# A change to a kernel

A Trainium2 kernel in raw Bass. Each change is traced through the code before it is run; then its result is given, and at the end why.

## The inputs

From the reference program:

~~~python
D_MODEL = 1024
BATCH = 1
SEQ = 512
DEPTH = 2
N_MIXERS = 2
POOL_WINDOWS = (2, 4, 8, 16)
N_POOL_GROUPS = len(POOL_WINDOWS)
POOL_GROUP_DIM = D_MODEL // N_POOL_GROUPS
HEAD_DIM = 64
N_HEADS = D_MODEL // HEAD_DIM
DIL_CONFIGS = ((128, 1), (512, 4), (2048, 16))
N_DIL_GROUPS = len(DIL_CONFIGS)
ATTN_WIDTH = N_HEADS * HEAD_DIM
QKV_WIDTH = N_DIL_GROUPS * 3 * ATTN_WIDTH
D_FF = 2816
MACARON_WEIGHT = 0.5
ALPHA = (2.0 * DEPTH) ** 0.25
BETA = (8.0 * DEPTH) ** -0.25
LN_EPS = 1e-5
MASK_VALUE = -1e30
RET_HEADS = 4
RET_DK = 64
RET_DV = 128
RET_CHUNK = 128
RET_THETA = 10000.0
DSA_HEADS = 8
DSA_KV_HEADS = 2
DSA_DH = 64
DSA_ROT = DSA_DH // 4
ROPE_THETA = 500000.0
IDX_HEADS = 4
IDX_DH = 64
IDX_ROT = IDX_DH // 4
TOPK_MAX = 256
Q_BLOCK = 128
GLA_HEADS = 4
GLA_DK = 64
GLA_DV = 128
GLA_RANK = 16
GLA_TAU = 16.0
GLA_CHUNK = 64
N_BRANCH = 3
RMS_EPS = 1e-6
RET_W = RET_HEADS * RET_DV
DSA_W = DSA_HEADS * DSA_DH
GLA_W = GLA_HEADS * GLA_DV
_drawn_inputs = setup_inputs
def setup_inputs(seed=0):
    out = dict(first_inputs(seed))
    for name, value in second_inputs(seed + 1).items():
        if name != "x":
            out[name + "_2"] = value
    return out
def setup_inputs(seed=0):
    import zlib
    import numpy as np
    out = dict(_drawn_inputs(seed))
    spreads = {}
    factors = {'pre_norm_2': 5.792,
     'post_norm_2': 8.0,
     'gla_w_lr_2': 8.0,
     'gla_b_lr_2': 49.888,
     'w_br_dsa_2': 4.236}
    for name, (base, spread) in spreads.items():
        noise = np.random.default_rng([zlib.crc32(name.encode()), seed]).standard_normal(out[name].shape)
        drawn = base * np.exp(spread * noise) if base else spread * noise
        out[name] = jnp.asarray(drawn.astype(out[name].dtype))
    for name, factor in factors.items():
        out[name] = (out[name] * factor).astype(out[name].dtype)
    return out
~~~

## The kernel

This version passes the check below. Parts that the changes do not touch are left out, as marked.

~~~python
from contextlib import ExitStack, contextmanager
import numpy as np
import concourse.bass as bass
from concourse import mybir
from concourse.alu_op_type import AluOpType as ALU
ACT = mybir.ActivationFunctionType
AX = mybir.AxisListType
F32 = mybir.dt.float32
F32R = mybir.dt.float32r
I32 = mybir.dt.int32
U8 = mybir.dt.uint8
P = 128
# ... lines 13 to 98 left out
def rolled(eng, count, raised):
    with eng.Fori(0, count) as i:
        before = {}
        for s, per in raised.items():
            before[s] = (s.made, s.rolled)
            s.rolled = i * per if s.rolled is None else s.rolled + i * per
        yield i
    for s, per in raised.items():
        made, outer = before[s]
# ... lines 108 to 110 left out
HALF = T // 2
# ... lines 112 to 116 left out
POOL_TILES = tuple(2 * g + m for g in POOL_ORDER for m in range(2))
# ... lines 118 to 142 left out
class Stage:
    def __init__(self, kind, index, per, base, chunk0):
        self.kind, self.index, self.per, self.base, self.chunk0 = kind, index, per, base, chunk0
# ... lines 146 to 162 left out
class Kernel:
    def __init__(self, nc, dram, stages, ctx):
# ... lines 165 to 176 left out
        self.ones = sb("ones", [P, P])
# ... lines 178 to 190 left out
        self.ps = ctx.enter_context(nc.psum_tensor("ps", [P, 8, T], F32))
# ... lines 192 to 207 left out
    def plan(self, stages):
        self.stages, self.segments, chunk = [], [], 0
        base = dict(PRIMED)
        for kind, index in stages:
            per, segs = self.describe(kind)(index)
            self.stages.append(Stage(kind, index, per, dict(base), chunk))
            self.stages[-1].index_in_kind = sum(o.kind == kind for o in self.stages) - 1
# ... lines 215 to 222 left out
    def describe(self, kind):
        return dict(start=self.stage_start, ffn=self.stage_ffn, pool=self.stage_pool, attn=self.stage_attn,
                    mixer=self.stage_mixer, end=self.stage_end)[kind]
    def allocate(self):
        kinds = {s.kind for s in self.stages}
        self.mixes = "mixer" in kinds
        for kind, make in (("ffn", self.memory_ffn), ("pool", self.memory_pool), ("attn", self.memory_attn),
                           ("mixer", self.memory_mixer)):
            if kind in kinds:
# ... lines 232 to 287 left out
    def arrival(self, pe, c, k):
        quarter = lambda t: -(-4 * (t + 1) // k) - 1
        def before(t):
            if t == 0 or quarter(t) > quarter(t - 1):
                self.wait_chunk(pe, c, quarter(t))
        return before
    def product(self, pe, slot, k, width, c0, out, xs, start=True, stop=True, before=None, count=True, t0=0, order=None):
        xh, xl = xs
        order = order or range(k)
        for t in order:
            if before:
                before(t)
# ... lines 300 to 314 left out
        return [(self.ln[:], d["ln"].rearrange("p (a u k) -> p a u k", a=2, u=6)),
                (self.identity[:], d["const_identity"]),
                (self.pool_scale[:], d["pool_scale"]),
                (self.slopes[:], d["const_slopes"].to_broadcast([P, 3 * HEADS])),
                (self.norms[:, 0], d["pre_norm_2"].rearrange("p (l k) -> p l k", l=DEPTH)),
                (self.norms[:, 1], d["post_norm_2"].rearrange("p (l k) -> p l k", l=DEPTH)),
                (self.ada_b[:], d["ada_b_2"].rearrange("p (l n) -> p l n", l=DEPTH)),
                (self.lr_b[:], d["gla_b_lr_2"].rearrange("p (l n) -> p l n", l=DEPTH)),
                (self.c_act[:], d["c_2"])]
    def wait_consts(self, eng):
        eng.wait_ge(self.consts_in, 16 * len(self.consts()))
    def act_start(self, act, st):
        act.sem_inc(self.s["gate_act"].sem, PRIMED["gate_act"])
        act.dma_start(self.x[:], self.dram["x_t"].rearrange("(k p) t -> p k t", p=P)).then_inc(self.x_in, 16)
        for dst, src in self.consts():
            act.dma_start(dst, src).then_inc(self.consts_in, 16)
        act.wait_ge(self.setup, 7)
        act.wait_ge(self.x_in, 16)
        for h in range(2):
            for k in range(KT):
                self.s["xh_ready"].up(self.nc.scalar.activation(self.half(self.xh[:, k], h), self.half(self.x[:, k], h), ACT.Copy))
        self.wait_consts(act)
        self.act_then(act, self.nc.scalar.activation(self.c_act[:], self.c_act[:], ACT.Silu))
    def dve_start(self, dve, st):
        nc, s = self.nc, self.s
        for n in ("hid", "hid_lo", "z_ready"):
            dve.sem_inc(s[n].sem, PRIMED[n])
        nc.vector.memset(self.zero[:], 0.0).then_inc(self.setup, 1)
        nc.vector.memset(self.ones[:], 1.0 / D).then_inc(self.setup, 1)
        for i, v in enumerate((LN_EPS, 4 * LN_EPS, RMS_EPS, np.pi / 2, 4 * RMS_EPS)):
            nc.vector.memset(self.eps[:, i:i + 1], v).then_inc(self.setup, 1)
        dve.wait_ge(self.x_in, 16)
        for h in range(2):
            for k in range(KT):
                low, full, high = (self.half(a[:, k], h) for a in (self.xl, self.x, self.xh))
                dve.wait_ge(s["xh_ready"].sem, st.at("xh_ready", KT * h + k + 1))
                s["acts"].up(nc.vector.tensor_tensor(low, full, high.bitcast(F32), ALU.subtract))
        self.wait_consts(dve)
    def pe_start(self, pe, st):
        pe.sem_inc(self.s["acc"].sem, PRIMED["acc"])
        pe.wait_ge(self.setup, 7)
        self.wait_consts(pe)
    def pool_start(self, pool, st):
        pool.sem_inc(self.s["w_lo"].sem, PRIMED["w_lo"])
    @staticmethod
    def half(ap, h, residue=False):
        if residue:
            return ap.rearrange("q (r p) -> q r p", r=4)[:, :, 64 * h:64 * h + 64]
        return ap[:, HALF * h:HALF * (h + 1)]
    TAIL_BANK, OFF_BANK, VAR_BANK = (6, 2), (4, 6), (5, 7)
    def shift_bank(self, st):
        return 0 if st.kind == "ffn" else 4
    @staticmethod
    def residual(st):
        return 2 * ALPHA if st.kind == "ffn" else ALPHA
    def off(self, h):
        return self.ps[:, self.OFF_BANK[h], 0:HALF]
    def var(self, h):
        return self.ps[:, self.VAR_BANK[h], 0:HALF]
    def rstd(self, h):
        return self.ps[:, self.VAR_BANK[h], HALF:T]
    def tail_square(self, m, h):
        return self.half(self.sq[:, m % 2], h)
    def pe_shift(self, pe, st):
        s = self.s
        pe.wait_ge(s["zsum_ready"].sem, st.at("zsum_ready", 1))
        s["mean_ready"].up(self.nc.tensor.matmul(self.ps[:, self.shift_bank(st)], self.ones[:], self.zsum[:], start=True, stop=True))
    def pe_half_sums(self, pe, st, h, parts=(0, 1, 2)):
        s = self.s
        for what in range(2):
            out, signal = ((self.off(h), "off_ready"), (self.var(h), "var_part"))[what]
            for n in parts:
                if n == 0:
                    pe.wait_ge(s["sums_ready"].sem, st.at("sums_ready", what + 1))
                    part = self.half((self.zsum, self.std)[what], h)
                else:
                    name = ("z_ready", "sq_ready")[what]
                    pe.wait_ge(s[name].sem, st.at(name, WHOLE + 2 * h + n))
                    part = self.tail_square(n - 1, h) if what else self.half(self.x[:, WHOLE + n - 1], h)
                mm = self.nc.tensor.matmul(out, self.ones[:], part, start=n == 0, stop=n == 2)
# ... lines 395 to 400 stand in the diff
        for h in range(2):
            for step in range(2 * KT):
                for n in range(2):
                    k = step - (self.LAG, KT)[h] * n
# ... lines 405 to 410 stand in the diff
                    if h == 0 and k % 2 == 0:
                        self.wait_chunk(pe, c + n, k // 2)
                    xh, xl = (self.half(a[:, k], h, residue) for a in (self.xh, self.xl))
                    for m in range(2):
                        out = self.half(self.ps[:, 2 * n + m], h, residue)
                        w = slice(k * 256 + m * P, k * 256 + m * P + P)
                        for q, (a, b) in enumerate(((self.wh, xh), (self.wh, xl), (self.wl, xh))):
                            mm = self.nc.tensor.matmul(out, a[:, (c + n) % 2, w], b, start=k == 0 and q == 0, stop=k == KT - 1 and q == 2)
                        if h == 1 and k == KT - 1:
                            s["acc"].up(mm)
                if h == 0 and step == 2 and before.kind != "start":
                    self.pe_half_sums(pe, before, 1)
    def pe_last(self, pe, st, chunks, xs, residue=False, sums=None):
        s = self.s
        xh, xl = xs
        at = 0
        sums = sums or self.pe_half_sums
        for n, (c, k, ready) in enumerate(chunks):
            last = n == len(chunks) - 1
            self.wait_chunk(pe, c)
            if ready:
                ready()
            for m, h in (((0, 0), (1, 0), (0, 1), (1, 1)) if last else ((0, 0), (0, 1), (1, 0), (1, 1))):
                if n == 0 and (m, h) == (0, 0) and "z_ready" in st.per:
                    pe.wait_ge(s["z_ready"].sem, st.at("z_ready", 4))
                out = self.tail_out(h, m, residue)
                for t in range(k):
                    if last and t == 3 and m != h:
                        sums(pe, st, 0, (2,) if h else (0, 1))
                    w = slice(t * 256 + m * P, t * 256 + m * P + P)
                    for q, (a, b) in enumerate(((self.wh, xh), (self.wh, xl), (self.wl, xh))):
                        mm = self.nc.tensor.matmul(out, a[:, c % 2, w], self.half(b(at + t), h, residue),
                                                   start=n == 0 and t == 0 and q == 0, stop=last and t == k - 1 and q == 2)
                if last and h == 0:
                    s["tail_mm"].up(mm)
                if h == 1:
                    s["acc"].up(mm)
            at += k
    def tail_out(self, h, m, residue=False):
        out = self.ps[:, self.TAIL_BANK[h] + m, 0:HALF]
        return out.rearrange("q (r p) -> q r p", r=4) if residue else out
    def dve_norm_sums(self, dve, st, ev, out_done, residue=False):
        nc, s = self.nc, self.s
        for m in range(2):
            ev(m)
        self.wait_complete(dve, st, KT - 1)
        dve.wait_ge(s["z_ready"].sem, st.at("z_ready", 2))
        s["zsum_ready"].up(nc.vector.tensor_tensor(self.zsum[:], self.x[:, 0], self.x[:, 1], ALU.add))
        dve.wait_ge(s["mean_ready"].sem, st.at("mean_ready", 1))
        mean = self.ps[:, self.shift_bank(st)]
        for m in (*range(2, KT), 0, 1):
            s["shifted"].up(nc.vector.scalar_tensor_tensor(self.x[:, m], mean, -4 / self.residual(st) if m >= 2 else -4.0, self.x[:, m], ALU.mult, ALU.add))
        steps = {}
        def sums(n, src, m):
            out = (self.zsum, self.std)[n]
            if m > 1:
                dve.wait_ge(s["dve_step"].sem, steps[n])
            ins = nc.vector.tensor_tensor(out, src[:, 0] if m == 1 else out, src[:, m], ALU.add)
            if m == WHOLE - 1:
                s["sums_ready"].up(ins)
            else:
                steps[n] = s["dve_step"].up(ins)
        def squared(m):
            dve.wait_ge(s["sq_ready"].sem, st.at("sq_ready", m + 1))
            sums(1, self.squares, m)
        dve.wait_ge(s["shifted"].sem, st.at("shifted", KT))
        sums(0, self.x, 1)
        for m in range(2, WHOLE):
            ev(m)
            if m > 2:
                squared(m - 2)
            dve.wait_ge(s["z_ready"].sem, st.at("z_ready", m + 1))
            sums(0, self.x, m)
        squared(WHOLE - 2)
        squared(WHOLE - 1)
        self.dve_norm(dve, st, lambda m, h: self.dve_tail(dve, st, m, h, out_done, residue))
    def wait_complete(self, dve, st, m):
        if st.per["x_ready"] >= KT:
            dve.wait_ge(self.s["x_ready"].sem, st.at("x_ready", m + 1))
    def dve_tail(self, dve, st, m, h, out_done, residue):
# ... lines 491 to 498 left out
        s["z_ready"].up(self.nc.vector.scalar_tensor_tensor(x, x, self.residual(st), self.tail_out(h, m, residue), ALU.mult, ALU.add))
    def splits(self, kind, index):
        return (kind, index) != ("ffn", 2 * DEPTH - 1)
    def act_complete(self, act, st):
        norm = self.stages[self.stages.index(st) - 1]
        if norm.kind == "start":
            return
        u = self.ln_of(norm.kind, norm.index)[0]
# ... lines 507 to 509 left out
    def act_norm(self, act, st):
        nc, s = self.nc, self.s
        u, eps = self.ln_of(st.kind, st.index)
# ... lines 513 to 517 left out
                    act.wait_ge(s["z_ready"].sem, st.at("z_ready", m + 1))
                out, src = self.squares[:, m], self.x[:, m]
            else:
                act.wait_ge(s["z_ready"].sem, st.at("z_ready", WHOLE + 2 * h + m + 1))
# ... lines 522 to 538 left out
        def tile(m, h):
            act.wait_ge(s["t_ready"].sem, st.at("t_ready", KT * h + m + 1))
            bias = self.ln[:, 1, u, m:m + 1]
            if self.splits(st.kind, st.index):
                hi, full, _ = self.split_views(st, m, h)
# ... lines 544 to 550 left out
        splits = self.splits(st.kind, st.index)
        self.act_then(act, nc.scalar.activation(self.eps[:, 5:6], self.ones[:, 0:1], ACT.Ln if splits else ACT.Sqrt))
# ... lines 553 to 584 left out
    def split_views(self, st, m, h):
        residue = (st.kind, st.index) == self.BEFORE_ATTN
# ... lines 587 to 589 left out
    def dve_norm(self, dve, st, tail):
        nc, s = self.nc, self.s
        splits = self.splits(st.kind, st.index)
        u = self.ln_of(st.kind, st.index)[0]
# ... lines 594 to 600 left out
                dve.wait_ge(s["z_ready"].sem, st.at("z_ready", WHOLE + 2 * h + m - WHOLE + 1))
            x = self.half(self.x[:, m], h)
            s["centred"].up(nc.vector.tensor_tensor(x, x, self.off(h), ALU.subtract))
        def scale(m, h):
            if m == 0:
                dve.wait_ge(s["std_ready"].sem, st.at("std_ready", h + 1))
            dve.wait_ge(s["centred"].sem, st.at("centred", KT * h + m + 1))
            x = self.half(self.x[:, m], h)
            s["t_ready"].up(nc.vector.scalar_tensor_tensor(x, x, self.ln[:, 0, u, m:m + 1], self.rstd(h), ALU.mult, ALU.mult))
        def low(m, h):
            if not splits:
                return
            dve.wait_ge(s["xh_ready"].sem, st.at("xh_ready", KT * h + m + 1))
            high, full, lo = self.split_views(st, m, h)
            s["acts"].up(nc.vector.scalar_tensor_tensor(lo, full, self.ln[:, 1, u, m:m + 1], high.bitcast(F32), ALU.add, ALU.subtract))
        def invert(h):
            dve.wait_ge(s["logs"].sem, st.at("logs", h + 1))
            s["std_ready"].up(nc.vector.reciprocal(self.rstd(h), self.half(self.zsum, h)))
        tail(0, 0)
        tail(1, 0)
        variance(0)
        if splits:
            for m in range(KT):
                centre(m, 0)
            for m in range(KT):
                scale(m, 0)
                if m:
                    low(m - 1, 0)
                if m == 1:
                    tail(0, 1)
                    tail(1, 1)
                if m == 5:
                    variance(1)
                if m > 5:
                    centre(2 * m - 12, 1)
                    centre(2 * m - 11, 1)
            low(KT - 1, 0)
            for m in range(4, KT):
                centre(m, 1)
            for m in range(KT):
                scale(m, 1)
                if m:
                    low(m - 1, 1)
            low(KT - 1, 1)
            return
        enter = self.stages[self.stages.index(st) + 1]
        def square(m, h):
            dve.wait_ge(s["x_ready"].sem, st.at("x_ready", KT + KT * h + m + 1))
            x = self.half(self.x[:, m], h)
            s["e_sq"].up(nc.vector.tensor_tensor(self.half(self.squares[:, m], h), x, x, ALU.mult))
        def tiles(h):
            for m in range(KT + 2):
                if m < KT:
                    scale(m, h)
                if m >= 2:
                    square(m - 2, h)
                if (m, h) == (1, 0):
                    tail(0, 1)
                    tail(1, 1)
                if (m, h) == (5, 0):
                    variance(1)
        centre(0, 0)
        centre(1, 0)
        invert(0)
        for m in range(2, KT):
            centre(m, 0)
        tiles(0)
        for m in range(KT):
            centre(m, 1)
        invert(1)
        dve.wait_ge(s["mod_ready"].sem, 2)
        self.dve_entry_invert(dve, enter, 0)
        self.dve_entry_tiles(dve, enter, 0)
        tiles(1)
        self.dve_entry_invert(dve, enter, 1)
        self.dve_entry_tiles(dve, enter, 1)
    ENTRY_BANK, IDX_K_BANK = (3, 4), 6
    def entry_mean(self, h):
        return self.ps[:, self.ENTRY_BANK[h], 0:HALF]
    def entry_std(self, h):
        return self.ps[:, self.ENTRY_BANK[h], HALF:T]
    def pe_entry(self, pe, st):
        s, c = self.s, st.chunk0
# ... lines 684 to 694 stand in the diff
                for n, width in ((0, 256), (1, P)):
                    k = step - self.LAG * n
                    if not 0 <= k < KT:
                        continue
                    if n == 0:
                        pe.wait_ge(s["acts"].sem, st.at("acts", KT * h + k + 1))
                    if h == 0 and k % 2 == 0:
                        self.wait_chunk(pe, c + n, k // 2)
                    xh, xl = (self.half(a[:, k], h) for a in (self.xh, self.xl))
                    for m in range(width // P):
                        out = self.half(self.ps[:, self.IDX_K_BANK if n else m], h)
                        w = slice(k * width + m * P, k * width + m * P + P)
                        for q, (a, b) in enumerate(((self.wh, xh), (self.wh, xl), (self.wl, xh))):
                            mm = self.nc.tensor.matmul(out, a[:, (c + n) % 2, w], b, start=k == 0 and q == 0, stop=k == KT - 1 and q == 2)
                        if h == 1 and k == KT - 1:
                            s["acc"].up(mm)
    def act_entry_root(self, act, st, h):
        s = self.s
        act.wait_ge(s["e_var"].sem, st.at("e_var", h + 1))
        s["e_root"].up(self.nc.scalar.activation(self.half(self.zsum, h), self.entry_mean(h), ACT.Sqrt, bias=self.eps[:, 2:3]))
    def act_entry_high(self, act, st, m, h):
        s = self.s
        act.wait_ge(s["e_scaled"].sem, st.at("e_scaled", KT * h + m + 1))
        s["xh_ready"].up(self.nc.scalar.activation(self.half(self.xh[:, m], h), self.half(self.mx_h[:, m], h), ACT.Identity,
                                                   bias=self.mod[:, st.index, m:m + 1]))
    def dve_entry_invert(self, dve, st, h):
        s = self.s
        dve.wait_ge(s["e_root"].sem, st.at("e_root", h + 1))
        s["e_std"].up(self.nc.vector.reciprocal(self.entry_std(h), self.half(self.zsum, h)))
    def dve_entry_tiles(self, dve, st, h):
        nc, s, n = self.nc, self.s, st.index
        def low(m):
            dve.wait_ge(s["xh_ready"].sem, st.at("xh_ready", KT * h + m + 1))
            s["acts"].up(nc.vector.scalar_tensor_tensor(self.half(self.xl[:, m], h), self.half(self.mx_h[:, m], h), self.mod[:, n, m:m + 1],
                                                        self.half(self.xh[:, m], h).bitcast(F32), ALU.add, ALU.subtract))
        dve.wait_ge(s["e_std"].sem, st.at("e_std", h + 1))
        for m in range(KT):
            s["e_scaled"].up(nc.vector.scalar_tensor_tensor(self.half(self.mx_h[:, m], h), self.half(self.x[:, m], h), self.mod[:, n, KT + m:KT + m + 1],
                                                            self.entry_std(h), ALU.mult, ALU.mult))
            if m:
                low(m - 1)
        low(KT - 1)
    EXIT_BANK = (4, 5)
    def exit_mean(self, h):
        return self.ps[:, self.EXIT_BANK[h], 0:HALF]
    def exit_std(self, h):
        return self.ps[:, self.EXIT_BANK[h], HALF:T]
    def pe_exit_sums(self, pe, st, h, parts=(0, 1, 2)):
        s = self.s
        for n in parts:
            if n == 0:
                pe.wait_ge(s["o_sum"].sem, st.at("o_sum", 1))
                part = self.half(self.std, h)
            else:
                pe.wait_ge(s["o_sq"].sem, st.at("o_sq", WHOLE + 2 * h + n))
                part = self.tail_square(n - 1, h)
            mm = self.nc.tensor.matmul(self.exit_mean(h), self.ones[:], part, start=n == 0, stop=n == 2)
        if n == 2:
            s["o_var"].up(mm)
    def act_exit(self, act, st):
        nc, s = self.nc, self.s
        enter = self.stages[self.stages.index(st) + 1]
        def tail_square(m, h):
            act.wait_ge(s["o_ev"].sem, st.at("o_ev", 2 * h + m + 1))
            s["o_sq"].up(nc.scalar.activation(self.tail_square(m, h), self.half(self.mx_o[:, WHOLE + m], h), ACT.Square))
        def root(h):
            act.wait_ge(s["o_var"].sem, st.at("o_var", h + 1))
            s["o_root"].up(nc.scalar.activation(self.half(self.zsum, h), self.exit_mean(h), ACT.Sqrt, bias=self.eps[:, 2:3]))
        def entry_square(m, h):
            act.wait_ge(s["x_out"].sem, st.at("x_out", KT * h + m + 1))
            s["e_sq"].up(nc.scalar.activation(self.half(self.squares[:, m], h), self.half(self.x[:, m], h), ACT.Square))
        for m in range(WHOLE):
            act.wait_ge(s["acc"].sem, self.acc(self.chunk_of(st, "out", m // 2), m % 2))
            t = s["lin_ev"].up(nc.scalar.activation(self.mx_o[:, m], self.ps[:, m % 2], ACT.Copy, scale=0.5))
            act.wait_ge(s["lin_ev"].sem, t)
            if m >= 2:
                act.wait_ge(s["o_add"].sem, st.at("o_add", max(1, m - 2)))
            s["o_sq"].up(nc.scalar.activation(self.sq[:, m % 2], self.mx_o[:, m], ACT.Square))
        self.act_then(act, nc.scalar.activation(self.eps[:, 5:6], self.ones[:, 0:1], ACT.Sqrt))
        act.wait_ge(s["o_sum"].sem, st.at("o_sum", 1))
        tail_square(0, 0)
        tail_square(1, 0)
        root(0)
        if enter.kind == "end":
# ... lines 779 to 797 left out
    def dve_exit(self, dve, st):
# ... lines 799 to 832 left out
        if enter.kind == "end":
# ... lines 834 to 863 left out
    def pe_ffn(self, pe, st):
        s, c0, ps = self.s, st.chunk0, self.ps
# ... lines 866 to 869 left out
        with rolled(pe, FT // 2 - 1, {s["acc"]: 4, **({s["ada_mm"]: 1} if ada else {})}) as i:
            for part, (c, freed) in enumerate(((c0 + 2, "gate_act"), (c0 + 3, "hid_lo"))):
                for m in range(2):
                    pe.wait_ge(s[freed].sem, st.at(freed, m + 1) + 2 * i)
                    self.product(pe, c % 2, KT, 256, m * P, ps[:, 2 * part + m], self.x_parts(),
                                 before=self.arrival(pe, c + 2 * i, KT) if m == 0 else None)
# ... lines 876 to 892 left out
                        pe.wait_ge(s["z_ready"].sem, st.at("z_ready", n - 3))
# ... lines 894 to 901 left out
        if not self.splits(st.kind, st.index):
# ... lines 903 to 948 left out
            s["z_ready"].up(nc.vector.scalar_tensor_tensor(self.x[:, m], self.x[:, m], 2 * ALPHA,
                                                           self.ps[:, 4 + m % 4], ALU.mult, ALU.add))
# ... lines 951 to 954 left out
    def ln_of(kind, n):
        return {"ffn": [(0, 1), (2, 1), (3, 1), (5, 1)], "pool": [(1, 0)], "attn": [(4, 0)]}[kind][n]
# ... lines 957 to 962 left out
    def pe_out(self, pe, st, c1, xs, before=None, residue=False):
        for pair in range(3):
            self.wait_chunk(pe, c1 + pair)
            for m in range(2):
                n = 2 * pair + m
                if n >= 4:
                    pe.wait_ge(self.s["z_ready"].sem, st.at("z_ready", n - 3))
                self.product(pe, (c1 + pair) % 2, KT, 256, m * P, self.ps[:, n % 4], xs, before=before if n == 0 else None)
# ... lines 971 to 991 left out
    def pe_pool(self, pe, st):
        s, ps = self.s, self.ps
        self.pe_first(pe, st)
        for j in range(2, GROUPS):
            c = st.chunk0 + j
            for m in range(2):
                self.product(pe, c % 2, KT, 256, m * P, ps[:, 2 * j + m], self.x_parts(),
                             before=self.arrival(pe, c, KT) if m == 0 else None)
# ... lines 1000 to 1009 left out
        self.pe_out(pe, st, st.chunk0 + GROUPS + 1, ((lambda t: self.y_h[:, t]), (lambda t: self.y_l[:, t])),
                    before=lambda t: pe.wait_ge(s["y_lo"].sem, st.at("y_lo", POOL_TILES.index(t) + 1)))
    def act_pool(self, act, st):
        nc, s, ps = self.nc, self.s, self.ps
# ... lines 1014 to 1046 left out
        nc, s, ps = self.nc, self.s, self.ps
# ... lines 1048 to 1089 left out
            s["z_ready"].up(nc.vector.scalar_tensor_tensor(self.x[:, m], self.x[:, m], ALPHA, ps[:, m % 4], ALU.mult, ALU.add))
# ... lines 1091 to 1117 left out
        nc, s, ps = self.nc, self.s, self.ps
# ... lines 1119 to 1140 left out
        nc, s, ps = self.nc, self.s, self.ps
# ... lines 1142 to 1157 left out
        nc, s, ps = self.nc, self.s, self.ps
# ... lines 1159 to 1217 left out
    def pe_attn_half(self, pe, st, quad, j, m):
# ... lines 1219 to 1228 left out
        if j % 3 < 2:
            self.product(pe, c % 2, KT, 256, m * P, self.ps[:, m], self.x_parts(), before=arrive)
        else:
            self.values(pe, c % 2, 256, 0, 256, m, *self.x_tiles(), before=arrive)
    def pe_attn(self, pe, st):
# ... lines 1234 to 1257 left out
        self.pe_out(pe, st, st.chunk0 + 9 * QUADS, ((lambda t: self.at_oh[:, t]), (lambda t: self.at_ol[:, t])),
                    before=lambda t: pe.wait_ge(s["o_lo"].sem, st.at("o_lo", t + 1)), residue=True)
    def values(self, pe, slot, stride, c0, width, m, xh, xl, before=None):
        for r in (2 * m, 2 * m + 1):
            out = self.ps[:, m, (r % 2) * 256:(r % 2) * 256 + width]
            for t in range(KT):
                if before and r == 2 * m:
                    before(t)
# ... lines 1266 to 1310 left out
        nc, s, ps = self.nc, self.s, self.ps
# ... lines 1312 to 1344 left out
            s["z_ready"].up(nc.vector.scalar_tensor_tensor(x, x, ALPHA, ps[:, m % 4].rearrange("q (r p) -> q r p", r=4), ALU.mult, ALU.add))
        self.dve_norm_sums(dve, st, ev, lambda m: self.acc(c1 + 3, m), True)
    @staticmethod
    def tables_of(stage):
        if stage.kind == "mixer":
            return 0 if stage.index_in_kind else 7
        return dict(pool=1, attn=3).get(stage.kind, 0)
# ... lines 1352 to 1378 left out
    def pe_ada(self, pe, j, bank):
        s = self.s
        pe.wait_ge(s["ada_mul"].sem, KT * j + KT)
        for m in range(ADA_GROUP // P):
            mm = self.nc.tensor.matmul(self.ps[:, bank, m:m + 1], self.sq[:, 0, m * P:(m + 1) * P], self.ones[:, 0:1], start=True, stop=True)
        s["ada_mm"].up(mm)
    def dve_ada_out(self, dve, j, bank):
# ... lines 1386 to 1388 left out
        s["ada_out"].up(self.nc.vector.scalar_tensor_tensor(mod, self.ps[:, bank, 0:n], float(D), b, ALU.mult, ALU.add))
# ... lines 1390 to 1433 left out
        def at(name, slot, shape, dt=F32):
# ... lines 1435 to 1459 left out
    def chunk_of(self, st, name, at=0):
# ... lines 1461 to 1487 left out
    def pe_project_pieces(self, pe, st, name, at=0, before=None):
# ... lines 1489 to 1547 left out
    def pe_project(self, pe, st, name, mp=0, at=0, before=None, halves=(0, 1), between=None):
        c = self.chunk_of(st, name, at)
        self.wait_chunk(pe, c)
        for m in halves:
            self.wait_bank(pe, st, self.lin(name) + 2 * mp + m)
            self.product(pe, c % 2, KT, P if name == "idx_k" else 256, m * P, self.ps[:, m], self.x_parts(), before=before if m == 0 else None)
# ... lines 1554 to 1572 left out
        s, ps = self.s, self.ps[:, m]
# ... lines 1574 to 1621 left out
    def dve_fill(self, dve, st):
        for name in FILL[FILL.index("gla_a"):]:
# ... lines 1624 to 1638 left out
            elif name != "lr":
                for _ in range(2 if name == "gla_a" else 4):
# ... lines 1641 to 1675 left out
    def dve_rope(self, dve, st, name):
        nc, s = self.nc, self.s
        n = self.ROPE_ORDER.index(name)
        buf, table, _ = self.rope_tile(name)
# ... lines 1680 to 1726 left out
        both = self.ps[:, 6:8, 0:width]
# ... lines 1728 to 1731 left out
        width, at = (qt + 1) * P, self.SCORE_AT[qt]
# ... lines 1733 to 1745 left out
    def dve_choose_rounds(self, dve, qt, rounds):
        v = self.nc.vector
        score = self.score[:, self.SCORE_AT[qt]:self.SCORE_AT[qt] + (qt + 1) * P]
        for _ in range(rounds):
# ... lines 1750 to 1868 left out
    def pe_head(self, pe, st, n):
# ... lines 1870 to 1875 left out
        s["hvar"].up(self.nc.tensor.matmul(self.ps[:, self.var_bank(n)], self.ones[:], self.sq[:, n % 2], start=True, stop=True))
# ... lines 1877 to 1927 left out
        nc, s, ps = self.nc, self.s, self.ps
# ... lines 1929 to 1942 left out
        for n, (j, i, w, at) in enumerate(todo):
# ... lines 1944 to 1963 left out
    def act_across(self, act, st, tt, l):
        nc, s = self.nc, self.s
        for hh in range(2):
# ... lines 1967 to 1969 left out
            bank = self.level_bank(tt, l, hh)
            parts = [((0, P), (0, P)), ((5 * P, 6 * P), (P, 2 * P))] if l == 7 else [((P, 5 * P), (0, 4 * P))]
            for (a, b), (c, d) in parts:
                ins = nc.scalar.activation(self.so[:, hh, a:b], self.ps[:, bank, c:d], ACT.Copy)
# ... lines 1974 to 2009 left out
        nc, s, ps = self.nc, self.s, self.ps
# ... lines 2011 to 2025 left out
    def pe_mixer(self, pe, st):
        s, ps = self.s, self.ps
# ... lines 2028 to 2039 left out
        for _ in range(3):
# ... lines 2041 to 2048 left out
        for _ in range(9):
# ... lines 2050 to 2100 left out
        for mp in range(3):
            self.pe_project(pe, st, "out", mp=mp, at=mp, before=self.x_tile(pe, st, 3 * KT) if mp == 0 else None)
# ... lines 2103 to 2105 left out
        if enter.kind == "mixer":
# ... lines 2107 to 2111 left out
        s, ps, name = self.s, self.ps, "mix_gla"
# ... lines 2113 to 2140 left out
    def act_mixer(self, act, st):
        nc, s, ps = self.nc, self.s, self.ps
# ... lines 2143 to 2154 left out
        for _ in range(3):
# ... lines 2156 to 2160 left out
        for _ in range(9):
# ... lines 2162 to 2248 left out
        nc, s, ps = self.nc, self.s, self.ps
# ... lines 2250 to 2349 left out
    def sp_end(self, sp, st):
        dst = self.dram["out_t"].rearrange("(k p) t -> p k t", p=P)
        for h in range(2):
            for m in range(0, KT, 2):
                sp.wait_ge(self.s["x_out"].sem, st.at("x_out", KT * (h - 2) + m + 2))
                sp.dma_start(dst[:, m:m + 2, HALF * h:HALF * (h + 1)], self.x[:, m:m + 2, HALF * h:HALF * (h + 1)]).then_inc(self.out_done, 16)
        sp.wait_ge(self.out_done, 16 * KT)
    def walk(self, eng, programs):
        for st in self.stages:
            if st.kind in programs:
                programs[st.kind](eng, st)
# ... lines 2361 to 2364 left out
    def programs(self, block):
        @block.sync
        def _(sp):
# ... lines 2368 to 2370 left out
        def _(pool):
# ... lines 2372 to 2374 left out
        def _(pe):
# ... lines 2376 to 2378 left out
        def _(act):
# ... lines 2380 to 2382 left out
        def _(dve):
# ... lines 2384 to 2408 left out
def kernel(**inputs):
# ... lines 2410 to 2413 left out
    dram = {n[3:]: nc.dram_tensor(n, a.shape, mybir.dt.from_np(a.dtype), kind="ExternalInput").ap() for n, a in given.items()}
    dram["out_t"] = nc.dram_tensor("out_t", (D, T), F32, kind="ExternalOutput").ap()
# ... lines 2416 to 2418 left out
~~~

## The check

Each version is built for the chip and then run in the instruction-level simulator with its race detector on. The run must end, and the outputs must be finite and agree with the reference within bounds. A version can fail by a data race, a semaphore race, a deadlock, NaN or inf, wrong values, a read of memory that it has not written, or a refusal by the build. The simulator fills memory that was never written with NaN and refuses most reads of bytes that still belong to an earlier tile.

## Change 1, to the kernel above

~~~diff
--- before.py
+++ after.py
@@ -395,6 +395,10 @@
             if n == 2:
                 s[signal].up(mm)
     LAG = 2
+    def pe_spin(self, bank, at, n):
+        out = self.ps[:, bank, at:at + P]
+        for _ in range(n):
+            self.nc.tensor.matmul(out, self.ones[:], self.ones[:], start=True, stop=True)
     def pe_first(self, pe, st, residue=False):
         s, c = self.s, st.chunk0
         before = self.stages[self.stages.index(st) - 1]
@@ -405,6 +409,8 @@
                     if not 0 <= k < KT:
                         continue
                     if n == 0:
+                        if h == 0 and k < 2 and before.kind != "start":
+                            self.pe_spin(self.OFF_BANK[0], HALF, 5)
                         pe.wait_ge(s["acts"].sem, st.at("acts", KT * h + k + 1 - 2 * KT))
                     if (h, n, k) == (0, 1, 0):
                         pe.wait_ge(s["z_ready"].sem, st.at("z_ready", 0))
@@ -684,11 +690,13 @@
         before = self.stages[self.stages.index(st) - 1]
         for h in range(2):
             if h == 0 and before.kind == "ffn":
+                self.pe_spin(self.ENTRY_BANK[0], HALF, 24)
                 pe.wait_ge(s["centred"].sem, before.at("centred", 2 * KT))
             for m in range(KT):
                 pe.wait_ge(s["e_sq"].sem, st.at("e_sq", KT * h + m + 1))
                 mm = self.nc.tensor.matmul(self.entry_mean(h), self.ones[:], self.half(self.squares[:, m], h), start=m == 0, stop=m == KT - 1)
             s["e_var"].up(mm)
+            self.pe_spin(self.ENTRY_BANK[1 - h], 0 if h else HALF, 14)
             if h == 0:
                 pe.wait_ge(s["lin_ev"].sem, st.at("lin_ev", 0))
             for step in range(KT + self.LAG):
~~~

### Trace

1. Hunks in order.
 - Hunk 1 adds `pe_spin(bank, at, n)`: n matmuls of `self.ones` by `self.ones` into `ps[:, bank, at:at + P]`, start and stop both true, with no wait and no increment.
 - Hunk 2, in `pe_first`, calls it with bank `OFF_BANK[0]` = 4, columns 256:384, 5 matmuls, for h = 0, n = 0, k = 0 and 1, ahead of the `acts` wait.
 - Hunk 3, in `pe_entry`, adds 24 matmuls into bank 3, columns 256:384, ahead of the `centred` wait. It also adds 14 after each `e_var`: bank 4, columns 256:384 for h = 0, and bank 3, columns 0:128 for h = 1.

2. Operands. `ones` is [128,128], written by the DVE `memset`, and `pe_start` waits `setup` 7 before any matmul. The output is 128 fp32 columns in one bank, so the form matches `pe_shift`, which also feeds `self.ones` to TensorE. No semaphore count moves, so no wait target changes and no cycle can arise from counts.

3. Accumulation bits. Each spin starts a group, and the Trainium skill's PSUM page says such a start clears the bits of the whole bank but not its data. Is a group open in bank 3 or 4 at any spin?
 - In `pe_first`, the bank 4 group of `off(0)` has already ended with n = 2, inside `pe_last`.
 - In `pe_entry` at h = 0, the bank 3 group ended at m = 7 before the bank 4 spin, and `entry_mean(1)` begins later with start at m = 0.
 - At h = 1, bank 3's group is long over.
 No partial sum is lost.

4. The 24-matmul spin, bank 3. The last earlier foreign reader is `dve_tail(1, 1)`: `TAIL_BANK[1] + 1` = 3, columns 0:256. The half-1 sums wait `z_ready` at WHOLE + 2 + 2, which is that tail's increment. For the unsplit ffn, that call lies in the omitted body after `if not self.splits(st.kind, st.index):`, so it cannot be quoted. The printed start of `pe_entry` has no such sums, which points there. `entry_std(0)` is written only after `e_var`, later in PE order. No conflict is shown.

5. The h = 0 spin of 14, bank 4. After an ffn, `centred` at 2*KT has passed, so all `off(0)` reads are over. After a mixer, bank 4 holds `exit_mean(0)` and `exit_std(0)`, the latter over columns 256:512. PE has waited `e_sq` 8, and ACT's `entry_square` waits `x_out` for all eight half-0 tiles. The consuming lines of `dve_exit` are left out; on the printed chain, those tiles are finished.

6. The h = 1 spin of 14, bank 3, columns 0:128. DVE reads `entry_std(0)` from the same bank. In the h = 0 projection, PE waits `acts` up to 8. `low(KT - 1)` follows the eighth `e_scaled` on DVE, so the last read of `entry_std(0)` precedes that increment. ACT's root read of `entry_mean(0)` came earlier still. This place is ordered.

7. `pe_first`, first trip: h = 0, step = 0, n = 0, k = 0. The spin runs before `pe.wait_ge(s["acts"].sem, ...)`. What has PE observed? In `pe_last`'s final chunk, sums parts (0, 1) come at (m, h) = (1, 0) and part 2 at (0, 1). The remaining matmuls of (0, 1) and (1, 1) follow without any wait on DVE's centring. The part-2 wait concerns `z_ready` and `sq_ready`, both before centring.

8. What does DVE do then? After `variance(0)`, the split path runs `centre(m, 0)` for m = 0 to 7, each reading `self.off(h)`, that is bank 4, columns 0:256, on all 128 partitions. `centred` is not waited on by PE here. The first `acts` increment, `low(0, 0)`, comes after all eight reads, but the k = 0 spin stands ahead of that wait. Nothing orders five TensorE writes to bank 4 against those eight reads.

9. Do disjoint columns close it? They do not: the PSUM page states that TensorE writing and VectorE reading one bank and quadrant collide even at different addresses, with wrong data read. The leftover tail matmuls may delay the spin, but delay is not an order. The k = 1 spin follows `acts` for k = 0, hence all the half-0 centring, and is sound.

10. Weighing: the bytes of every spin look dead, so values and NaN are not the first concern. The unordered bank 4 access in the k = 0 trip recurs at each `pe_first` after a norm. It should be reported as a PSUM bank conflict, unless the detector compares only bytes or only actual overlap in time. The forecast is a data race.

Verdict before the run: it fails with a data race (chance of passing: 36 in 100).

### Result

The version failed with a data race.

~~~text
PsumBankConflict: PSUM bank conflict (core 0): PE WRITE(ps) and the earlier DVE READ(ps) both use PSUM bank 4, partitions 0-31, and nothing orders them: the earlier instruction is DVE instruction #211 and engine PE is only synchronized with DVE instructions through #202.
Prior Instruction I-22736 : DVE TensorTensor wait:S[z_ready]>=12 out=[dt.float32@x_set+3584:[[4096, 128], [1, 256]]] in=[dt.float32@x_set+3584:[[4096, 128], [1, 256]], dt.float32@ps_set+2048:[[4096, 128], [1, 256]]] op=AluOpType.subtract  update:S[centred]++1
Current Instruction I-5414 :  PE Matmult out=[dt.float32@ps_set+2304:[[4096, 128], [1, 128]]] in=[dt.float32@ones_set:[[128, 128], [1, 128]], dt.float32@ones_set:[[128, 128], [1, 128]]] start_tensor_calc=True stop_tensor_calc=True tile_size=(128, 128) tile_position=(0, 0) 
~~~

## Trying a fix

Steps 7 and 8 of the trace found it: PE's `pe_spin` Matmult writes `ps` bank 4 (`ps_set+2304`) before the `acts` wait, and DVE #211, a `centre(m, 0)` subtract of `off(0)` (`ps_set+2048`), lies beyond #202, PE's last DVE synchronization. The missing order is a wait for half-0 `centred`.

~~~diff
--- before.py
+++ after.py
@@ -411,4 +411,5 @@
                     if n == 0:
                         if h == 0 and k < 2 and before.kind != "start":
+                            pe.wait_ge(s["centred"].sem, before.at("centred", KT))
                             self.pe_spin(self.OFF_BANK[0], HALF, 5)
                         pe.wait_ge(s["acts"].sem, st.at("acts", KT * h + k + 1 - 2 * KT))
~~~

The wait puts all eight half-0 reads of bank 4 before the spin, which still stands ahead of the `acts` wait. Those reads need only sums that `pe_last` has already issued, so no cycle arises, and later `centred` increments follow the counted ones on DVE. No count moves. The remaining risk is a conflict in banks 3 or 4 inside `pe_entry`, hidden so far because it comes later and rests partly on left-out lines. Chance of passing: 86 in 100.

The patched version passed the check.

The pass confirms that waiting for `centred` at `KT` orders the spin behind half-0 centring; the patched version was not run on a chip. The patch cures the fault. It gives up the spin's overlap with those eight subtracts, and its second wait, at k = 1, is redundant. "need only sums" is false: `tail(0, 0)` and `tail(1, 0)` also need `tail_out` products, likewise issued in `pe_last`.

## Why change 1 failed

The Trainium skill's PSUM page gives the rule: two engines on one bank and quadrant collide even at different addresses. Before the change, PE's first writes in `pe_first` stood behind the `acts` wait, and `low(0, 0)` makes that increment after all the half-0 centring on DVE.

A chip would be harmed too whenever the accesses overlap: by that page it raises `PSUM_COLLISION` and the reader mostly gets wrong data.

The trace in hindsight. The forecast of the failure was right. Steps 7 to 9 decided it, and they hold. The doubt in step 10, whether the detector "compares only bytes or only actual overlap in time", is settled: it reports an unordered pair by bank and partitions. Steps 4 and 5 rested on left-out lines, the unsplit ffn's sums and the body of `dve_exit`. The patched version passed with the entry spins in banks 3 and 4 unchanged, so the check found no conflict there, though they were not run on their own.

To carry over. When dummy matmuls are added ahead of a wait, list every ScalarE and VectorE access to the whole target bank that PE has not yet waited for; unused columns of that bank give no protection within a quadrant.
